# A change to a kernel

A Trainium2 kernel in Tile for eight cores. Each change is traced through the code before it is run; then its result is given, and at the end why.

## The inputs

From the reference program:

~~~python
D_MODEL = 1024
BATCH = 1
SEQ = 256
DEPTH = 2
CHUNK = 64
N_A_LAYERS = max(1, DEPTH // 2)
N_B_LAYERS = DEPTH - N_A_LAYERS
GLA_HEADS = 4
GLA_DK = D_MODEL // 2 // GLA_HEADS
GLA_DV = D_MODEL // GLA_HEADS
GLA_GATE_RANK = 16
GLA_GATE_TAU = 16.0
GLA_HK = GLA_HEADS * GLA_DK
GLA_HV = GLA_HEADS * GLA_DV
GLA_IN = 2 * GLA_HK + 2 * GLA_HV + GLA_GATE_RANK
DIFF_HEADS = 8
DIFF_DH = D_MODEL // (2 * DIFF_HEADS)
DIFF_DV = 2 * DIFF_DH
DIFF_QK = DIFF_HEADS * DIFF_DH
Q_BLOCK = 128
REL_BUCKETS = 32
REL_MAX_DIST = 128
MOE_GROUPS = 4
MOE_EXPERTS_PER_GROUP = 4
MOE_EXPERTS = MOE_GROUPS * MOE_EXPERTS_PER_GROUP
MOE_TOPK = 2
MOE_FF = D_MODEL // 2
DEEPNORM_ALPHA = (2.0 * DEPTH) ** 0.25
DEEPNORM_BETA = (8.0 * DEPTH) ** -0.25
LN_EPS = 1e-5
NEG_INF = -1e30
kernel_name = 'hybrid_gla_diffattn_hmoe_yoco'
_drawn_inputs = setup_float32
def setup_float32(seed: int = 0) -> dict:
    key = jax.random.key(0)
    ks = jax.random.split(key, 24)
    def nrm(k, shape, scale):
        return jax.random.normal(k, shape, jnp.float32) * scale
    D = D_MODEL
    return {
        'x': nrm(ks[0], (BATCH, SEQ, D), 1.0),
        'a_w_in': nrm(ks[1], (N_A_LAYERS, D, GLA_IN), D ** -0.5),
        'a_w_gate2': nrm(ks[2], (N_A_LAYERS, GLA_GATE_RANK, GLA_HK), GLA_GATE_RANK ** -0.5),
        'a_b_gate': nrm(ks[3], (N_A_LAYERS, GLA_HK), 0.1),
        'a_g_norm': 1.0 + nrm(ks[4], (N_A_LAYERS, GLA_HV), 0.02),
        'a_w_out': nrm(ks[5], (N_A_LAYERS, GLA_HV, D), GLA_HV ** -0.5 * DEEPNORM_BETA),
        'kv_w': nrm(ks[6], (D, 2 * DIFF_QK + DIFF_HEADS * DIFF_DV), D ** -0.5),
        'b_w_q': nrm(ks[7], (N_B_LAYERS, D, 2 * DIFF_QK), D ** -0.5),
        'b_lam_q1': nrm(ks[8], (N_B_LAYERS, DIFF_DH), 0.1),
        'b_lam_k1': nrm(ks[9], (N_B_LAYERS, DIFF_DH), 0.1),
        'b_lam_q2': nrm(ks[10], (N_B_LAYERS, DIFF_DH), 0.1),
        'b_lam_k2': nrm(ks[11], (N_B_LAYERS, DIFF_DH), 0.1),
        'b_g_sub': 1.0 + nrm(ks[12], (N_B_LAYERS, DIFF_DV), 0.02),
        'b_w_out': nrm(ks[13], (N_B_LAYERS, DIFF_HEADS * DIFF_DV, D), (DIFF_HEADS * DIFF_DV) ** -0.5 * DEEPNORM_BETA),
        'rel_table': nrm(ks[14], (REL_BUCKETS, DIFF_HEADS), 0.2),
        'moe_w_group': nrm(ks[15], (DEPTH, D, MOE_GROUPS), D ** -0.5),
        'moe_b_group': nrm(ks[16], (DEPTH, MOE_GROUPS), 0.01),
        'moe_w_router': nrm(ks[17], (DEPTH, D, MOE_EXPERTS), D ** -0.5),
        'moe_b_router': nrm(ks[18], (DEPTH, MOE_GROUPS, MOE_EXPERTS_PER_GROUP), 0.01),
        'moe_w_gate': nrm(ks[19], (DEPTH, MOE_EXPERTS, D, MOE_FF), D ** -0.5),
        'moe_w_up': nrm(ks[20], (DEPTH, MOE_EXPERTS, D, MOE_FF), D ** -0.5),
        'moe_w_down': nrm(ks[21], (DEPTH, MOE_EXPERTS, MOE_FF, D), MOE_FF ** -0.5 * DEEPNORM_BETA),
        'ln_g': 1.0 + nrm(ks[22], (DEPTH, 2, D), 0.02),
        'ln_b': nrm(ks[23], (DEPTH, 2, D), 0.02),
    }
def setup_float32(seed=0):
    import zlib
    import numpy as np
    out = dict(_drawn_inputs(seed))
    spreads = {}
    factors = {'a_b_gate': 4.601,
     'a_g_norm': 7.799,
     'b_lam_k1': 8.0,
     'b_lam_q2': 8.0,
     'b_g_sub': 8.0,
     'moe_b_group': 7.457,
     'moe_b_router': 7.872}
    for name, (base, spread) in spreads.items():
        noise = np.random.default_rng([zlib.crc32(name.encode()), seed]).standard_normal(out[name].shape)
        drawn = base * np.exp(spread * noise) if base else spread * noise
        out[name] = jnp.asarray(drawn.astype(out[name].dtype))
    for name, factor in factors.items():
        out[name] = (out[name] * factor).astype(out[name].dtype)
    return out
def setup_inputs():
    return {k: jnp.asarray(v).astype(jnp.bfloat16) for k, v in setup_float32(0).items()}
~~~

## The kernel

This version passes the check below. Parts that the changes do not touch are left out, as marked.

~~~python
import math
import numpy as np
import concourse.bass as bass
from concourse import mybir
BF = mybir.dt.bfloat16
F32 = mybir.dt.float32
I32 = mybir.dt.int32
ALU = mybir.AluOpType
ACT = mybir.ActivationFunctionType
AX = mybir.AxisListType
G = [list(range(8))]
R8 = ("core_a", "core_b", "hbm")
R4 = ("core_a", "core_b")
ALPHA = 4.0 ** 0.25
EPS = 1e-5
LAMBDA_INIT = 0.8 - 0.6 * math.exp(-0.3)
CAPS = (64, 96)
def input_shard_spec():
    return {
        "a_w_gate2": (None, None, R4),
        "a_b_gate": (None, R4),
        "a_g_norm": (None, R8),
        "a_w_out": (None, R8, None),
        "b_w_out": (None, R8, None),
        "rel_table": (None, R8),
        "moe_w_gate": (None, R8, None, None),
        "moe_w_up": (None, R8, None, None),
        "moe_w_down": (None, R8, None, None),
    }
def rel_bucket_of(rel):
    n = abs(rel)
    base = 16 if rel > 0 else 0
    if n < 8:
        return base + n
    large = 8
    for i, edge in enumerate(BUCKET_EDGES):
        if n >= edge:
            large = 9 + i
    return base + min(large, 15)
BUCKET_EDGES = (12, 16, 23, 32, 46, 64, 91)
C_ID, C_TRI, C_PRE, C_PM, C_U, C_CH, C_END = 0, 128, 256, 384, 512, 576, 578
B_E, B_SJ, B_END = 0, 384, 512
def token_key(p):
    return (p // 64) * 16 + p % 16
def pair_key(p):
    return (p // 32) * 16 + p % 16
def row_block():
    p = np.arange(128)
    rows = np.tile(np.concatenate([p, token_key(p), pair_key(p)])[None, :], (128, 1))
    cols = np.stack([p, p // 64 * 64, ((p // 16) % 4) * 32 + token_key(p), p % 16, p % 16 + 16, p // 64, token_key(p), pair_key(p)], 1)
    return np.concatenate([rows, cols], 1).astype(np.float32)
def short_block():
    c = np.zeros((32, B_END), np.float32)
    for idx in range(383):
        c[rel_bucket_of(idx - 255), B_E + idx] = 1.0
    p = np.arange(128)
    c[(p // 16) % 4, B_SJ + p] = 1.0
    return c
def kernel(tc, ins, outs):
# ... lines 60 to 69 left out
    with ExitStack() as es:
        sb = es.enter_context(tc.sbuf_pool(name="sb", bufs=1))
        wk_ = es.enter_context(tc.sbuf_pool(name="wk", bufs=2))
        ps = es.enter_context(tc.psum_pool(name="ps", bufs=7))
        pz = es.enter_context(tc.psum_pool(name="pz", bufs=1))
        dr = es.enter_context(tc.tile_pool(name="dr", bufs=1, space=bass.MemoryType.DRAM))
        def bank(dt=F32, cols=512):
            return ps.tile([128, cols], dt, name="bank", tag="bank")
        def T(name, shape, dt=BF):
            return sb.tile(shape, dt, name=name)
        def dma(after=None, **kw):
            d = tc.keep_in_program_order(nc.sync.dma_start(**kw))
            for g in after or ():
                tc.add_manual_dep(d.ins, g.ins.name, sync_dep)
            return d
# ... lines 85 to 92 left out
        def load_rw(l, put):
            for part, n in enumerate(("moe_w_group", "moe_w_router")):
                put(out=rwp[part][:, l], in_=ins[n][l].rearrange("(j c h) e -> c j (h e)", j=4, h=2))
        load_rw(0, nc.scalar.dma_start)
        sel = T("sel", [128, 128], F32)
        col = row[:, 0:128]
        def cmp(dst, src, k, op, mul=None):
            nc.vector.tensor_scalar(dst, src, sca[:, k:k + 1], mul, op0=op, **({} if mul is None else dict(op1=ALU.mult)))
        cmp(cst[:, C_ID:C_ID + 128], col, 0, ALU.is_equal)
# ... lines 102 to 147 left out
        def moe_pieces(l):
            out_ = []
            for e in range(2):
                for dst, n in ((ewg[l][e], "moe_w_gate"), (ewu[l][e], "moe_w_up")):
                    src = ins[n][l, e].rearrange("(k p) f -> p k f", p=128)
                    for h in range(2):
                        out_.append((dst[:, h * 4:(h + 1) * 4, :], src[:, h * 4:(h + 1) * 4, :]))
            for h in range(2):
                for e in range(2):
                    src = ins["moe_w_down"][l, e].rearrange("(k p) f -> p k f", p=128)
                    out_.append((ewd[l][e][:, :, h * 512:(h + 1) * 512], src[:, :, h * 512:(h + 1) * 512]))
            return out_
        pieces = [moe_pieces(l) for l in range(2)]
        def split(l, at, k):
            dst, src = pieces[l][at]
            pieces[l][at:at + 1] = [(dst[:, :k], src[:, :k]), (dst[:, k:], src[:, k:])]
        split(0, 6, 1)
        def load_pieces(l, n, after=None):
            for _ in range(n):
                dst, src = pieces[l].pop(0)
                dma(after, out=dst, in_=src)
        wqk = T("wqk", [128, 8, 4, 64])
        wav = T("wav", [128, 8, 128])
        kvw = ins["kv_w"][:, :].rearrange("(k p) f -> p k f", p=128)
        qw = ins["b_w_q"][0].rearrange("(k p) f -> p k f", p=128)
        def load_attn_qk(after=None):
            for i, (src, base) in enumerate(((qw, 0), (qw, 512), (kvw, 0), (kvw, 512))):
                dma(after, out=wqk[:, :, i, :], in_=src[:, :, bass.ds(pid_s * 64 + base, 64)])
        def load_attn_v(after=None):
            dma(after, out=wo[1][:], in_=ins["b_w_out"][0])
            dma(after, out=wav[:], in_=kvw[:, :, bass.ds(pid_s * 128 + 1024, 128)])
        load_pieces(0, 3)
        ones_bf = T("ones_bf", [128, 512])
        nc.vector.memset(ones_bf[:], 1.0)
        ones32 = T("ones32", [1, 128], F32)
# ... lines 183 to 187 left out
        copy_rr = [0]
        def evac(dst, src):
            copy_rr[0] ^= 1
            if copy_rr[0]:
                return nc.vector.tensor_copy(dst, src)
            return nc.scalar.copy(dst, src)
        mm = nc.tensor.matmul
        eps_t = T("eps_t", [128, 1], F32)
        nc.vector.memset(eps_t[:], EPS)
        scr = T("scr", [128, 1], F32)
        pinned = tc.keep_in_program_order
        order_dep = mybir.DependencyInfo(mybir.DependencyClass.NoSync, mybir.DependencyReason.DATA)
        def table(f, behind=None):
            a = nc.scalar.activation(scr[:], eps_t[:], f)
            gates["table"] = a
            if behind is None:
                pinned(a)
            else:
                tc.add_manual_dep(a.ins, behind.ins.name, order_dep)
        gates = {}
        def warm(n):
            b = bank()
            for _ in range(n):
                pinned(mm(b[:], lhsT=ones_bf[:, 0:128], rhs=ones_bf[:], start=True, stop=True))
# ... lines 212 to 259 left out
        td = dr.tile([128 * 384], BF, name="td")
        skew = td[127:127 + 128 * 383].rearrange("(p f) -> p f", p=128)
        nc.vector.tensor_tensor(kd[:], kp[:, 0:256], ek[:, 0:256], op=ALU.mult)
        S = T("S", [128, 3, 128], F32)
# ... lines 264 to 291 left out
        def ln_params(hf, put):
            for i, dst in enumerate((lng, lnb)):
                b = bank()
                pinned(mm(b[:], lhsT=sht[0:4, B_SJ:B_SJ + 128], rhs=lnp[:, i, hf * 2:hf * 2 + 2, :], start=True, stop=True))
                pinned(put(dst[:, hf * 2:hf * 2 + 2, :].rearrange("p a f -> p (a f)"), b[:]))
# ... lines 297 to 304 left out
        osq = T("osq", [128, 256])
        pinned(nc.scalar.activation(osq[:], op2[:, 0:256], ACT.Square))
        rstd = T("rstd", [128, 2], F32)
        rsd = T("rsd", [128, 2], F32)
        ybuf = T("ybuf", [128, 2, 1024])
        recv = T("recv", [128, 2, 1024])
        def outproj0():
            b = bank()
            for tt in range(2):
                pinned(mm(b[:, tt:tt + 1], lhsT=osq[:, tt * 128:(tt + 1) * 128], rhs=onesq[:, 0:1], start=True, stop=True))
            pinned(nc.scalar.copy(ssq[:], b[:, 0:2]))
            for t in range(2):
                for hf in range(2):
                    b = bank()
                    pinned(mm(b[:], lhsT=og[:, t * 128:(t + 1) * 128], rhs=wo[0][:, hf * 512:(hf + 1) * 512], start=True, stop=True))
                    dst = ybuf[:, t, hf * 512:(hf + 1) * 512]
                    if hf == 0:
                        v_ = pinned(nc.vector.tensor_copy(dst, b[:]))
                    else:
                        a_ = pinned(nc.scalar.copy(dst, b[:]))
            return v_, a_
# ... lines 326 to 328 left out
        alphaI = T("alphaI", [128, 128], F32)
# ... lines 330 to 336 left out
        def ln_columns():
            b = bank(BF, 1024)
            for l in range(2):
                for i in range(2):
                    for hf in range(2):
                        c = ((l * 2 + i) * 2 + hf) * 4
                        pinned(nc.tensor.transpose(b[:, c:c + 4], lnp[:, i, 2 * l, hf:256:2], ident[0:4, 0:4]))
                        half = slice(hf * 128, (hf + 1) * 128)
                        pinned(nc.tensor.transpose(b[:, 32 + c:36 + c], lnp[:, i, 2 * l, half], ident[0:4, 0:4]))
            pinned(nc.vector.tensor_copy(gbT[:].rearrange("p l i h j -> p (l i h j)"), b[:, 0:32]))
            pinned(nc.vector.tensor_copy(gbE[:].rearrange("p l i h j -> p (l i h j)"), b[:, 32:64]))
        def norm_evac(l, k, dst, src):
            g, b = (gbE[:, l, i, k % 2, k // 2:k // 2 + 1] for i in range(2))
            if k % 2 == 0:
                nc.vector.tensor_scalar(dst, src, g, b, op0=ALU.mult, op1=ALU.add)
            else:
                nc.scalar.activation(dst, src, ACT.Identity, scale=g, bias=b)
        def router_prep(l):
            for part, c0, w in ((0, 0, 4), (1, 4, 16)):
                pinned(nc.scalar.copy(rw[:, l, :, c0:c0 + w], rwp[part][:, l].rearrange("c j (h e) -> c (j h) e", h=2)))
            for hf in range(2):
                pinned(nc.vector.tensor_tensor(
                    rwg[:, l].rearrange("p (j h) e -> p h j e", h=2)[:, hf], rw[:, l].rearrange("p (j h) e -> p h j e", h=2)[:, hf],
                    gbT[:, l, 0, hf].unsqueeze(2).to_broadcast([128, 4, 20]), op=ALU.mult))
        def router_consts(l, b):
            pinned(mm(b[:, 20:40], lhsT=ones_bf[0:1, 0:128], rhs=rb[:, l, :], start=True, stop=False))
            for k in range(8):
                pinned(mm(b[:, 20:40], lhsT=gbT[:, l, 1, k % 2, k // 2:k // 2 + 1].to_broadcast([128, 128]), rhs=rw[:, l, k, :],
                          start=False, stop=(k == 7)))
            for k in range(8):
                pinned(mm(b[:, 0:20], lhsT=nones[:], rhs=rwg[:, l, k, :], start=(k == 0), stop=(k == 7)))
        def router_keep(l, b):
            pinned(nc.vector.tensor_copy(rc[:, l].rearrange("p a e -> p (a e)"), b[:, 0:40]))
        own = T("own", [128, 2, 64])
        nc.gpsimd.memset(own[:], 0.0)
        zero = T("zero", [128, 128])
        nc.gpsimd.memset(zero[:], 0.0)
        hi = float(np.float32(ALPHA).astype(ml_dtypes.bfloat16))
        mine = nc.vector.snap(pid_v * 16)
        for part, v in enumerate((hi, ALPHA - hi)):
            for u in range(2):
                nc.vector.tensor_scalar(own[:, part, u * 48:u * 48 + 16], ident[:, bass.ds(mine, 16)], v, None, op0=ALU.mult)
        def residual_x():
            b = pz.tile([128, 512], F32, name="zb")
            pinned(mm(b[:, 0:256], lhsT=zero[:], rhs=ones_bf[:, 0:256], start=True, stop=False))
            for part in range(2):
                for u in range(2):
                    for g in range(4):
                        c0 = (g % 2) * 512 + u * 256
                        pinned(mm(b[g * 32:(g + 1) * 32, 0:256], lhsT=own[:, part, u * 32:u * 32 + 32],
                                  rhs=x_sb[:, g // 2, c0:c0 + 256], start=False, stop=False, tile_position=(0, g * 32)))
            return b
        def residual(res):
            b = pz.tile([128, 512], F32, name="zb")
            pinned(mm(b[:, 0:256], lhsT=alphaI[:], rhs=res, start=True, stop=False))
            return b
        ROWS = ((0, 0), (0, 1), (1, 0), (1, 1))
        HALVES = ((0, 0), (1, 0), (0, 1), (1, 1))
        def to_owner(b, order, mode=0):
            with tc.collective(replica_groups=G, shared_outs=[recv[:], ssr[:]] if mode else [recv[:]], sems=2 if mode else 1) as cc:
                m = 0
                def small(src):
                    return cc.remote_dma_broadcast_einops(
                        ssr[:], src, remote_sem=cc.sems[1], rearrange="R (S i) t -> S (R i) t", sizes=dict(S=8, i=16))
                if mode == 1:
                    m = small(ssq[:])
                n = 0
                for k, (t, hf) in enumerate(order):
                    cols = slice(hf * 512, (hf + 1) * 512)
                    n += cc.remote_dma_broadcast_einops(
                        recv[:, t, cols], ybuf[:, t, cols], remote_sem=cc.sems[0],
                        rearrange="R (S i) f -> S (R i) f", sizes=dict(S=8, i=16))
                    if mode == 2 and k == 3:
                        m = small(rstd[:])
                if mode:
                    cc.wait_inc(cc.sems[1], m, acquire=[ssr[:]])
                r = ssr
                if mode == 1:
                    q = bank()
                    pinned(mm(q[:, 0:2], lhsT=pair[:], rhs=ssr[:], start=True, stop=True))
                    pinned(nc.scalar.activation(rsd[:], q[:, 0:2], ACT.Sqrt, bias=eps_t[:]))
                    pinned(nc.vector.reciprocal(rstd[:], rsd[:]))
                    r = rstd
                if mode:
                    for t in range(2):
                        pinned(nc.vector.tensor_scalar(cu0[:, t, :], cst[:, C_U:C_U + 64], r[:, t:t + 1], None, op0=ALU.mult))
                if mode == 1:
                    q = bank()
                    router_consts(0, q)
                    router_keep(0, q)
                    ln_params(0, nc.scalar.copy)
                cc.wait_inc(cc.sems[0], n, acquire=[recv[:]])
            for u in range(2):
                for g in range(4):
                    c0 = (g % 2) * 512 + u * 256
                    lhsT = cu0[:, g // 2, u * 32:u * 32 + 32] if mode else cst[:, C_U + u * 32:C_U + u * 32 + 32]
                    mm(b[g * 32:(g + 1) * 32, 0:256], lhsT=lhsT,
                       rhs=recv[:, g // 2, c0:c0 + 256], start=False, stop=(u == 1), tile_position=(0, g * 32))
            return b
        hb = T("hb", [128, 256])
        h32 = T("h32", [128, 256], F32)
        zf = T("zf", [128, 256], F32)
        zu = T("zu", [128, 256], F32)
        zs = T("zs", [128, 256], F32)
        st2 = T("st2", [128, 2], F32)
        lnt = T("lnt", [128, 4], F32)
        def owner_ln(i, b):
            z = b[:, 0:256]
            nc.scalar.activation(zs[:], z, ACT.Square, accum_out=st2[:, 1:2])
            nc.vector.tensor_scalar(zf[:], z, 1.0, 0.0, op0=ALU.mult, op1=ALU.add, accum_out=st2[:, 0:1])
            s = bank()
            mm(s[:, 0:2], lhsT=sel[:], rhs=st2[:], start=True, stop=True)
            if i == 1:
                warm(4)
            nvar, sd, rs = (lnt[:, k:k + 1] for k in range(3))
            mean = s[:, 0:1]
            nc.vector.tensor_scalar(nvar, mean, mean, s[:, 1:2], op0=ALU.mult, op1=ALU.subtract)
            sq = nc.scalar.activation(sd, nvar, ACT.Sqrt, bias=eps_t[:], scale=-1.0)
            gates["sq"] = sq
            if i < 3:
                table(ACT.Exp, sq)
                gates["exp"] = gates["table"]
            nc.vector.scalar_tensor_tensor(zu[:], zf[:], mean, lng[:, i, :], op0=ALU.subtract, op1=ALU.mult)
            nc.vector.reciprocal(rs, sd)
            gates["hb"] = nc.vector.scalar_tensor_tensor(hb[:], zu[:], rs, lnb[:, i, :], op0=ALU.mult, op1=ALU.add)
            if i < 3:
                nc.vector.scalar_tensor_tensor(h32[:], zu[:], rs, lnb[:, i, :], op0=ALU.mult, op1=ALU.add)
        hT = T("hT", [128, 2, 128])
        def transpose_h():
            b = bank(BF, 1024)
            for hf in range(2):
                nc.tensor.transpose(b[:, hf * 128:(hf + 1) * 128], hb[:, hf * 128:(hf + 1) * 128], cst[:, C_PM:C_PM + 128])
            gates["hT"] = pinned(nc.vector.tensor_copy(hT[:].rearrange("p h t -> p (h t)"), b[:, 0:256]))
        hall = T("hall", [128, 2, 1024])
        w2 = T("w2", [128, 2, 2], F32)
        cmb = T("cmb", [32, 16], F32)
        lnt2 = T("lnt2", [32, 4], F32)
        sel32 = T("sel32", [128, 32], F32)
        nc.gpsimd.tensor_copy(sel32[:].rearrange("p (t i) -> p t i", t=2), sel[:].rearrange("p (t j i) -> p t j i", t=2, j=4)[:, :, 0, :])
        zb = T("zb", [128, 256])
        router_out = [None, None]
        def norm_route(l, bz):
            i = 2 * l
            z = bz[:, 0:256]
            gates["zb"] = pinned(nc.vector.tensor_scalar(zb[:], z, 1.0, 0.0, op0=ALU.mult, op1=ALU.add, accum_out=st2[:, 0:1]))
            pinned(nc.scalar.activation(zs[:], z, ACT.Square, accum_out=st2[:, 1:2]))
            bt = bank(BF, 1024)
            for hf in range(2):
                pinned(nc.tensor.transpose(bt[:, hf * 128:(hf + 1) * 128], zb[:, hf:256:2], cst[:, C_PM:C_PM + 128]))
            pinned(nc.vector.tensor_copy(hT[:].rearrange("p h t -> p (h t)"), bt[:, 0:256]))
            s = bank()
            s2 = bank()
            pinned(mm(s2[0:32, 0:2], lhsT=sel32[:], rhs=st2[:], start=True, stop=True))
            pinned(mm(s[:, 0:2], lhsT=sel[:], rhs=st2[:], start=True, stop=True))
            b = bank()
            for j in range(4):
                for hf in range(2):
                    k = j * 2 + hf
                    pinned(mm(b[0:32, 0:20], lhsT=hT[:, hf, j * 32:(j + 1) * 32],
                              rhs=rwg[:, l, k, :], start=(k == 0), stop=(k == 7)))
            nvar, sd, rs = (lnt[:, k:k + 1] for k in range(3))
            mean = s[:, 0:1]
            nv2, sd2, rs2 = (lnt2[:, k:k + 1] for k in range(3))
            mean2 = s2[0:32, 0:1]
            pinned(nc.vector.tensor_scalar(nv2, mean2, mean2, s2[0:32, 1:2], op0=ALU.mult, op1=ALU.subtract))
            pinned(nc.vector.tensor_scalar(nvar, mean, mean, s[:, 1:2], op0=ALU.mult, op1=ALU.subtract))
            pinned(nc.scalar.activation(sd2, nv2, ACT.Sqrt, bias=eps_t[0:32], scale=-1.0))
            sq = pinned(nc.scalar.activation(sd, nvar, ACT.Sqrt, bias=eps_t[:], scale=-1.0))
            table(ACT.Exp, sq)
            u = wk_.tile([32, 20], F32, name="u")
            pinned(nc.vector.scalar_tensor_tensor(u[:], rc[0:32, l, 0], mean2, b[0:32, 0:20], op0=ALU.mult, op1=ALU.add))
            pinned(nc.vector.reciprocal(rs2, sd2))
            lg = wk_.tile([32, 20], F32, name="lg")
            pinned(nc.vector.scalar_tensor_tensor(lg[:], u[:], rs2, rc[0:32, l, 1], op0=ALU.mult, op1=ALU.add))
            pinned(nc.vector.reciprocal(rs, sd))
            gates["hb"] = pinned(nc.vector.tensor_scalar(hb[:], zb[:], mean, rs, op0=ALU.subtract, op1=ALU.mult))
            gm = wk_.tile([32, 8], F32, name="gm")
            ngm, gs, rg, nm, es_, rq = (gm[:, k:k + 1] for k in range(6))
            pinned(nc.vector.tensor_reduce(ngm, lg[:, 0:4], axis=AX.X, op=ALU.max, negate=True))
            with tc.collective(replica_groups=G, shared_outs=[hall[:], w2[:]], sems=2) as cc:
                n = 0
                for t in range(2):
                    n += cc.remote_dma_broadcast_einops(
                        hall[:, t, :], hb[t * 64:(t + 1) * 64, :], remote_sem=cc.sems[0],
                        repeat="R (j i) f -> S (R i) (j f)", sizes=dict(j=4, i=16, f=256))
                ge = wk_.tile([32, 4], F32, name="ge")
                pen = wk_.tile([32, 4], F32, name="pen")
                pinned(nc.vector.tensor_scalar(pen[:], lg[:, 0:4], ngm, 1e30, op0=ALU.add, op1=ALU.mult))
                em = wk_.tile([32, 16], F32, name="em")
                pinned(nc.vector.tensor_tensor(em[:].rearrange("p (g e) -> p g e", g=4), lg[:, 4:20].rearrange("p (g e) -> p g e", g=4),
                                               pen[:].unsqueeze(2).to_broadcast([32, 4, 4]), op=ALU.add))
                pinned(nc.vector.tensor_reduce(nm, em[:], axis=AX.X, op=ALU.max, negate=True))
                m8 = wk_.tile([32, 8], F32, name="m8")
                pinned(nc.vector.max(m8[:], em[:]))
                ex = wk_.tile([32, 16], F32, name="ex")
                router_out[1] = pinned(nc.scalar.activation(ex[:], em[:], ACT.Exp, bias=nm))
                pinned(nc.scalar.activation(ge[:], lg[:, 0:4], ACT.Exp, bias=ngm, accum_out=gs))
                ex2 = wk_.tile([32, 16], F32, name="ex2")
                gates["ex2"] = pinned(nc.vector.scalar_tensor_tensor(ex2[:], em[:], m8[:, 1:2], ex[:], op0=ALU.is_ge, op1=ALU.mult, accum_out=es_))
                pinned(nc.vector.reciprocal(rq, es_))
                pinned(nc.vector.reciprocal(rg, gs))
                gates["cmb"] = router_out[0] = pinned(nc.vector.tensor_scalar(cmb[:], ex2[:], rq, rg, op0=ALU.mult, op1=ALU.mult))
                if l == 0:
                    warm(9)
                else:
                    warm(9)
                m = cc.remote_dma_broadcast_einops(
                    w2[:], cmb[:], remote_sem=cc.sems[1],
                    rearrange="R (t i) (S e) -> S (R i) t e", sizes=dict(S=8, t=2, i=16, e=2))
                pinned(nc.vector.scalar_tensor_tensor(zu[:], z, mean, lng[:, i, :], op0=ALU.subtract, op1=ALU.mult))
                pinned(nc.vector.scalar_tensor_tensor(h32[:], zu[:], rs, lnb[:, i, :], op0=ALU.mult, op1=ALU.add))
                cc.wait_inc(cc.sems[0], n, acquire=[hall[:]])
                cc.wait_inc(cc.sems[1], m, acquire=[w2[:]])
        iota = row[:, 1:97]
        posm = T("posm", [128, 4], F32)
        w2h = T("w2h", [128, 4], F32)
        P_ = T("P_", [128, 2, 2 * 96])
        Pw = T("Pw", [128, 2, 2 * 96])
        PwT = T("PwT", [128, 2, 256])
        xe = xT
        hd = T("hd", [128, 2, 4, 128])
        tg = T("tg", [128, 2, 384], F32)
# ... lines 559 to 564 left out
        def moe_round(l):
            C = CAPS[l]
# ... lines 567 to 570 left out
            for t in range(2):
                pinned(nc.vector.tensor_tensor(Pv[:, t, :].rearrange("p (e s) -> p e s", e=2), it.unsqueeze(1).to_broadcast([128, 2, C]),
                                               posm[:, 2 * t:2 * t + 2].unsqueeze(2).to_broadcast([128, 2, C]), op=ALU.is_equal))
            nc.vector.tensor_scalar(w2h[:], w2[:].rearrange("p t e -> p (t e)"), 0.5, None, op0=ALU.mult)
            for t in range(2):
                nc.gpsimd.tensor_tensor(Pwv[:, t, :].rearrange("p (e s) -> p e s", e=2), Pv[:, t, :].rearrange("p (e s) -> p e s", e=2),
                                        w2h[:, 2 * t:2 * t + 2].unsqueeze(2).to_broadcast([128, 2, C]), op=ALU.mult)
            nc.vector.tensor_reduce(cnt_f[0:1, 0:1], cnt_src[-1][0:1, 4:6], axis=AX.X, op=ALU.max)
            nc.vector.tensor_copy(cnt_i[:], cnt_f[0:1, 0:1])
            kb = 512 // (2 * C)
            for q in range(8 // kb):
                b = bank()
                for kk in range(kb):
                    k = q * kb + kk
                    for t in range(2):
                        mm(b[:, kk * 2 * C:(kk + 1) * 2 * C], lhsT=hall[:, t, k * 128:(k + 1) * 128],
                           rhs=Pv[:, t, :], start=(t == 0), stop=(t == 1))
                for kk in range(kb):
                    norm_evac(l, q * kb + kk, xe[:, q * kb + kk, 0:2 * C], b[:, kk * 2 * C:(kk + 1) * 2 * C])
            for e in range(2):
                gb = []
                for w in (ewg[l][e], ewu[l][e]):
                    b = bank()
                    for m in range(4):
                        for k in range(8):
                            mm(b[:, m * C:(m + 1) * C], lhsT=w[:, k, m * 128:(m + 1) * 128], rhs=xe[:, k, e * C:(e + 1) * C],
                               start=(k == 0), stop=(k == 7))
                    gb.append(b[:, 0:4 * C])
                tgv, tuv = tg[:, e, 0:4 * C], tu[:, e, 0:4 * C]
                nc.scalar.activation(tgv, gb[0], ACT.Tanh, scale=0.5)
                nc.vector.scalar_tensor_tensor(tuv, tgv, 1.0, gb[0], op0=ALU.add, op1=ALU.mult)
                nc.vector.tensor_tensor(hd[:, e, :, 0:C], tuv.rearrange("p (m s) -> p m s", m=4),
# ... lines 603 to 632 left out
            for hf in range(2):
                for t in range(2):
                    b = bank()
                    cols = slice(hf * 512, (hf + 1) * 512)
                    if two:
                        mm(b[:], lhsT=PwT[:, 0, t * 128:(t + 1) * 128], rhs=ye[:, 0, cols], start=True, stop=True)
                    else:
                        for e in range(2):
                            mm(b[:], lhsT=PwT[0:C, e, t * 128:(t + 1) * 128], rhs=ye[0:C, e, cols], start=(e == 0), stop=(e == 1))
                    tail[t] = evac(ybuf[:, t, cols], b[:])
        def moe_dense(l):
            for t in range(2):
                b = bank(BF, 1024)
                for k in range(8):
                    nc.tensor.transpose(b[:, k * 128:(k + 1) * 128], hall[:, t, k * 128:(k + 1) * 128], ident)
                for k in range(8):
                    norm_evac(l, k, xe[:, k, t * 128:(t + 1) * 128], b[:, k * 128:(k + 1) * 128])
            tgd = tg[:].rearrange("p e s -> p (e s)")[:, 0:512]
            tud = tu[:].rearrange("p e s -> p (e s)")[:, 0:512]
            hdd = ye[:, 0, 0:512]
            for t in range(2):
                for e in range(2):
                    gb = []
                    for w in (ewg[l][e], ewu[l][e]):
                        b = bank()
                        for k in range(8):
                            mm(b[:], lhsT=xe[:, k, t * 128:(t + 1) * 128], rhs=w[:, k, :], start=(k == 0), stop=(k == 7))
                        gb.append(b)
                    nc.scalar.activation(tgd, gb[0][:], ACT.Tanh, scale=0.5)
                    nc.vector.scalar_tensor_tensor(tud, tgd, 1.0, gb[0][:], op0=ALU.add, op1=ALU.mult)
                    nc.vector.scalar_tensor_tensor(hdd, tud, w2h[:, 2 * t + e:2 * t + e + 1], gb[1][:], op0=ALU.mult, op1=ALU.mult)
                    b = bank(BF, 1024)
                    for m in range(4):
                        nc.tensor.transpose(b[:, m * 128:(m + 1) * 128], hdd[:, m * 128:(m + 1) * 128], ident)
                    evac(hd[:, e, :, :].rearrange("p m s -> p (m s)"), b[:, 0:512])
                for hf in range(2):
                    b = bank()
                    for e in range(2):
                        for m in range(4):
                            mm(b[:], lhsT=hd[:, e, m, :], rhs=ewd[l][e][:, m, hf * 512:(hf + 1) * 512],
                               start=(e + m == 0), stop=(e + m == 4))
                    evac(hall[:, t, hf * 512:(hf + 1) * 512], b[:])
            nc.gpsimd.tensor_copy(ybuf[:], hall[:])
        def moe(l, loads):
            C = CAPS[l]
            w2f = w2[:].rearrange("p t e -> p (t e)")
            mask = wk_.tile([128, 4], BF, name="mask")
# ... lines 680 to 689 left out
            moe_round(l)
            z = residual(h32[:])
            loads(tuple(tail.values()))
            n = nc.values_load(cnt_i[0:1, 0:1], engines=(mybir.EngineType.PE, mybir.EngineType.DVE, mybir.EngineType.Activation, mybir.EngineType.Pool),
                               min_val=0, max_val=256)
            with tc.If(n > C):
                moe_dense(l)
            nc.scalar.activation(scr[:], ybuf[:, 1, 1023:1024], ACT.Sqrt, bias=eps_t[:], scale=0.0)
            return z
        gs_ = outproj0()
        load_pieces(0, 3, gs_)
        z = residual_x()
        ln_columns()
        router_prep(0)
        to_owner(z, ROWS, 1)
        norm_route(0, z)
        load_pieces(0, 1, (gates["hb"],))
        load_pieces(0, 6, (gates["ex2"],))
        dma(out=td[:].rearrange("(p f) -> p f", p=128), in_=trow[:])
        load_attn_qk()
        for i, n in enumerate(("b_lam_q1", "b_lam_k1", "b_lam_q2", "b_lam_k2")):
            dma(out=lamv[:, i, :], in_=ins[n][:, :])
        dma(out=gsub[:], in_=ins["b_g_sub"][:, :].rearrange("o p -> p o"))
        dma(out=Bt[0:64, 0:192], in_=skew[0:64, 0:192])
        dma(out=Bt[64:128, :], in_=skew[64:128, 0:256])
        def loads0(g):
            load_pieces(1, 1, g)
            load_rw(1, dma)
            load_attn_v(g)
# ... lines 719 to 736 left out
        for t in range(2):
            K = 128 * (t + 1)
# ... lines 739 to 743 left out
        lb = pz.tile([128, 512], F32, name="zb")
# ... lines 745 to 748 left out
        with tc.collective(replica_groups=G, shared_outs=[hTa[:]], sems=1) as cc:
            n = cc.remote_dma_broadcast_einops(hTa[:], hT[:].rearrange("p h t -> p (h t)"), remote_sem=cc.sems[0], repeat="R p f -> S p R f")
            cc.wait_inc(cc.sems[0], n, acquire=[hTa[:]])
        hv = hTa[:].rearrange("p r (h j t i) -> p h j t r i", h=2, t=2, j=4)
        def hblk(k):
            return hv[:, k % 2, k // 2]
# ... lines 755 to 775 left out
        obs = [None, None]
        def heads(t):
            obs[t] = [bank(), bank()]
            for ob in obs[t]:
                for kk in range(t + 1):
                    pinned(mm(ob[:, 0:128], lhsT=va[:, kk, :], rhs=wT[:, t + kk, :], start=(kk == 0), stop=(kk == t)))
        for t in (1, 0):
            for sc in range(2):
                K = 128 * (t + 1)
# ... lines 785 to 788 left out
        for t in (1, 0):
            K = 128 * (t + 1)
            bs = sb_[2 * t:2 * t + 2]
            st = wk_.tile([128, 6], F32, name="st")
            pb = wk_.tile([128, 512], BF, name="pb")
# ... lines 794 to 798 left out
            dg = wk_.tile([128, 2, 128], BF, name="dg")
            nc.vector.tensor_scalar(dg[:, 0, :], ident, st[:, 4:5], None, op0=ALU.mult)
            last_dg = nc.vector.tensor_scalar(dg[:, 1, :], ident, st[:, 5:6], lam, op0=ALU.mult, op1=ALU.mult)
            if t == 1:
                va_copy = nc.vector.tensor_copy(va[:].rearrange("p t v -> p (t v)"), vb[:, 0:256])
                tc.add_manual_dep(va_copy.ins, last_dg.ins.name, order_dep)
# ... lines 805 to 809 left out
            if t == 1:
                nc.vector.tensor_copy(wT[:, 1:3, :].rearrange("p a b -> p (a b)"), b[:, 0:K])
            else:
                tb0 = b
            if t == 1:
                heads(1)
        table(ACT.Sqrt, last_exp)
        sb2 = bank()
        outs1 = {}
        def rows(t):
            cols = slice(t * 128, (t + 1) * 128)
            pinned(nc.vector.tensor_scalar(og[:, cols], obs[t][0][:, 0:128], gs2[:, 0:1], None, op0=ALU.mult))
            pinned(nc.scalar.activation(osq[:, cols], obs[t][1][:, 0:128], ACT.Square))
        def project(t, hf):
            b = outs1[t, hf] = bank()
            pinned(mm(b[:], lhsT=og[:, t * 128:(t + 1) * 128], rhs=wo[1][:, hf * 512:(hf + 1) * 512], start=True, stop=True))
        def keep(t, hf, put):
            return pinned(put(ybuf[:, t, hf * 512:(hf + 1) * 512], outs1[t, hf][:]))
        rows(1)
        pinned(nc.vector.tensor_copy(wT[:, 0, :], tb0[:, 0:128]))
        project(1, 0)
        heads(0)
        project(1, 1)
        g0 = keep(1, 0, nc.scalar.copy)
        rows(0)
        g1 = keep(1, 1, nc.scalar.copy)
        project(0, 0)
        project(0, 1)
        for t in (1, 0):
            pinned(mm(sb2[:, t:t + 1], lhsT=osq[:, t * 128:(t + 1) * 128], rhs=onesq2[:, 0:1], start=True, stop=True))
        keep(0, 0, nc.vector.tensor_copy)
        keep(0, 1, nc.scalar.copy)
        pinned(nc.scalar.activation(rsd[:], sb2[:, 0:2], ACT.Sqrt, bias=eps_t[:]))
        gs_ = (pinned(nc.vector.reciprocal(rstd[:], rsd[:])),)
        router_keep(1, lb)
        z = residual(h32[:])
        load_pieces(1, 2, gs_)
        to_owner(z, ((1, 0), (1, 1), (0, 0), (0, 1)), 2)
        norm_route(1, z)
        load_pieces(1, 3, (gates["ex2"],))
        z = moe(1, lambda g: None)
        to_owner(z, HALVES)
        owner_ln(3, z)
        ov = out[0].rearrange("(t p) d -> t p d", p=128)
        with tc.collective(replica_groups=G, shared_outs=[hall[:]], sems=2) as cc:
            ns = [cc.remote_dma_broadcast_einops(
                hall[:, t, :], hb[t * 64:(t + 1) * 64, :], remote_sem=cc.sems[t],
                repeat="R (j i) f -> S (R i) (j f)", sizes=dict(j=4, i=16, f=256)) for t in range(2)]
            for t in range(2):
                cc.wait_inc(cc.sems[t], ns[t], acquire=[hall[:, t, :]])
        for t in range(2):
            nc.sync.dma_start(out=ov[t], in_=hall[:, t, :])
~~~

## The check

Each version is built for the chip and then run in the instruction-level simulator with its race detector on. The run must end, and the outputs must be finite and agree with the reference within bounds. A version can fail by a data race, a semaphore race, a deadlock, NaN or inf, wrong values, a read of memory that it has not written, or a refusal by the build. The simulator fills memory that was never written with NaN and refuses most reads of bytes that still belong to an earlier tile. Tile gives a tile its slot at its first write; tiles of one tag take their slots in the order in which the code first writes them, while other ready work may be reordered; a deadlock over slots is found when the kernel is built. The race detector takes semaphore waits and drains, with what follows from them, as order. Queue order serves between TensorE's matmuls and transposes, except in the row-tile case below; on another engine it does not order a compute instruction's write after an earlier compute instruction's read, whatever the distance. It also counts as data races, when nothing orders them, two engines on one PSUM bank and 32-partition quadrant, reads included; two matmuls from different row tiles of one tiling mode into one bank and quadrant; and two Pool instructions in which different Q7 cores both read or both write the same 16 partitions, the cores being counted from each operand's start partition. A wait on an engine's compute instruction covers its earlier compute instructions. Most reads of SBUF or PSUM bytes last written under another tensor's name are refused, padding included.

## Change 1, to the kernel above

~~~diff
--- before.py
+++ after.py
@@ -161,7 +161,9 @@
         def split(l, at, k):
             dst, src = pieces[l][at]
             pieces[l][at:at + 1] = [(dst[:, :k], src[:, :k]), (dst[:, k:], src[:, k:])]
-        split(0, 6, 1)
+        split(0, 6, 3)
+        split(0, 6, 2)
+        split(0, 3, 1)
         def load_pieces(l, n, after=None):
             for _ in range(n):
                 dst, src = pieces[l].pop(0)
@@ -176,7 +178,7 @@
         def load_attn_v(after=None):
             dma(after, out=wo[1][:], in_=ins["b_w_out"][0])
             dma(after, out=wav[:], in_=kvw[:, :, bass.ds(pid_s * 128 + 1024, 128)])
-        load_pieces(0, 3)
+        load_pieces(0, 4)
         ones_bf = T("ones_bf", [128, 512])
         nc.vector.memset(ones_bf[:], 1.0)
         ones32 = T("ones32", [1, 128], F32)
@@ -345,9 +347,9 @@
                         pinned(nc.tensor.transpose(b[:, 32 + c:36 + c], lnp[:, i, 2 * l, half], ident[0:4, 0:4]))
             pinned(nc.vector.tensor_copy(gbT[:].rearrange("p l i h j -> p (l i h j)"), b[:, 0:32]))
             pinned(nc.vector.tensor_copy(gbE[:].rearrange("p l i h j -> p (l i h j)"), b[:, 32:64]))
-        def norm_evac(l, k, dst, src):
+        def norm_evac(l, k, dst, src, on_vector):
             g, b = (gbE[:, l, i, k % 2, k // 2:k // 2 + 1] for i in range(2))
-            if k % 2 == 0:
+            if on_vector:
                 nc.vector.tensor_scalar(dst, src, g, b, op0=ALU.mult, op1=ALU.add)
             else:
                 nc.scalar.activation(dst, src, ACT.Identity, scale=g, bias=b)
@@ -377,7 +379,8 @@
             for u in range(2):
                 nc.vector.tensor_scalar(own[:, part, u * 48:u * 48 + 16], ident[:, bass.ds(mine, 16)], v, None, op0=ALU.mult)
         def residual_x():
-            b = pz.tile([128, 512], F32, name="zb")
+            return residual_x1(pz.tile([128, 512], F32, name="zb")), residual_x1(bank())
+        def residual_x1(b):
             pinned(mm(b[:, 0:256], lhsT=zero[:], rhs=ones_bf[:, 0:256], start=True, stop=False))
             for part in range(2):
                 for u in range(2):
@@ -387,12 +390,13 @@
                                   rhs=x_sb[:, g // 2, c0:c0 + 256], start=False, stop=False, tile_position=(0, g * 32)))
             return b
         def residual(res):
-            b = pz.tile([128, 512], F32, name="zb")
+            return residual_to(pz.tile([128, 512], F32, name="zb"), res)
+        def residual_to(b, res):
             pinned(mm(b[:, 0:256], lhsT=alphaI[:], rhs=res, start=True, stop=False))
             return b
         ROWS = ((0, 0), (0, 1), (1, 0), (1, 1))
         HALVES = ((0, 0), (1, 0), (0, 1), (1, 1))
-        def to_owner(b, order, mode=0):
+        def to_owner(bs, order, mode=0):
             with tc.collective(replica_groups=G, shared_outs=[recv[:], ssr[:]] if mode else [recv[:]], sems=2 if mode else 1) as cc:
                 m = 0
                 def small(src):
@@ -406,7 +410,7 @@
                     n += cc.remote_dma_broadcast_einops(
                         recv[:, t, cols], ybuf[:, t, cols], remote_sem=cc.sems[0],
                         rearrange="R (S i) f -> S (R i) f", sizes=dict(S=8, i=16))
-                    if mode == 2 and k == 3:
+                    if mode == 2 and k == 2:
                         m = small(rstd[:])
                 if mode:
                     cc.wait_inc(cc.sems[1], m, acquire=[ssr[:]])
@@ -426,13 +430,11 @@
                     router_keep(0, q)
                     ln_params(0, nc.scalar.copy)
                 cc.wait_inc(cc.sems[0], n, acquire=[recv[:]])
-            for u in range(2):
-                for g in range(4):
+            for b, u, g in ((b, u, g) for b in bs for u in range(2) for g in range(4)):
                     c0 = (g % 2) * 512 + u * 256
                     lhsT = cu0[:, g // 2, u * 32:u * 32 + 32] if mode else cst[:, C_U + u * 32:C_U + u * 32 + 32]
                     mm(b[g * 32:(g + 1) * 32, 0:256], lhsT=lhsT,
                        rhs=recv[:, g // 2, c0:c0 + 256], start=False, stop=(u == 1), tile_position=(0, g * 32))
-            return b
         hb = T("hb", [128, 256])
         h32 = T("h32", [128, 256], F32)
         zf = T("zf", [128, 256], F32)
@@ -441,8 +443,8 @@
         st2 = T("st2", [128, 2], F32)
         lnt = T("lnt", [128, 4], F32)
         def owner_ln(i, b):
-            z = b[:, 0:256]
-            nc.scalar.activation(zs[:], z, ACT.Square, accum_out=st2[:, 1:2])
+            z, z2 = (x[:, 0:256] for x in b)
+            nc.scalar.activation(zs[:], z2, ACT.Square, accum_out=st2[:, 1:2])
             nc.vector.tensor_scalar(zf[:], z, 1.0, 0.0, op0=ALU.mult, op1=ALU.add, accum_out=st2[:, 0:1])
             s = bank()
             mm(s[:, 0:2], lhsT=sel[:], rhs=st2[:], start=True, stop=True)
@@ -471,15 +473,17 @@
         w2 = T("w2", [128, 2, 2], F32)
         cmb = T("cmb", [32, 16], F32)
         lnt2 = T("lnt2", [32, 4], F32)
+        mhalf = T("mhalf", [128, 1], F32)
+        nc.gpsimd.memset(mhalf[:], -0.5)
         sel32 = T("sel32", [128, 32], F32)
         nc.gpsimd.tensor_copy(sel32[:].rearrange("p (t i) -> p t i", t=2), sel[:].rearrange("p (t j i) -> p t j i", t=2, j=4)[:, :, 0, :])
         zb = T("zb", [128, 256])
         router_out = [None, None]
         def norm_route(l, bz):
             i = 2 * l
-            z = bz[:, 0:256]
+            z, z2 = (x[:, 0:256] for x in bz)
             gates["zb"] = pinned(nc.vector.tensor_scalar(zb[:], z, 1.0, 0.0, op0=ALU.mult, op1=ALU.add, accum_out=st2[:, 0:1]))
-            pinned(nc.scalar.activation(zs[:], z, ACT.Square, accum_out=st2[:, 1:2]))
+            pinned(nc.scalar.activation(zs[:], z2, ACT.Square, accum_out=st2[:, 1:2]))
             bt = bank(BF, 1024)
             for hf in range(2):
                 pinned(nc.tensor.transpose(bt[:, hf * 128:(hf + 1) * 128], zb[:, hf:256:2], cst[:, C_PM:C_PM + 128]))
@@ -487,44 +491,44 @@
             s = bank()
             s2 = bank()
             pinned(mm(s2[0:32, 0:2], lhsT=sel32[:], rhs=st2[:], start=True, stop=True))
-            pinned(mm(s[:, 0:2], lhsT=sel[:], rhs=st2[:], start=True, stop=True))
             b = bank()
             for j in range(4):
                 for hf in range(2):
                     k = j * 2 + hf
                     pinned(mm(b[0:32, 0:20], lhsT=hT[:, hf, j * 32:(j + 1) * 32],
                               rhs=rwg[:, l, k, :], start=(k == 0), stop=(k == 7)))
+            pinned(mm(s[:, 0:2], lhsT=sel[:], rhs=st2[:], start=True, stop=True))
             nvar, sd, rs = (lnt[:, k:k + 1] for k in range(3))
             mean = s[:, 0:1]
             nv2, sd2, rs2 = (lnt2[:, k:k + 1] for k in range(3))
             mean2 = s2[0:32, 0:1]
             pinned(nc.vector.tensor_scalar(nv2, mean2, mean2, s2[0:32, 1:2], op0=ALU.mult, op1=ALU.subtract))
-            pinned(nc.vector.tensor_scalar(nvar, mean, mean, s[:, 1:2], op0=ALU.mult, op1=ALU.subtract))
-            pinned(nc.scalar.activation(sd2, nv2, ACT.Sqrt, bias=eps_t[0:32], scale=-1.0))
-            sq = pinned(nc.scalar.activation(sd, nvar, ACT.Sqrt, bias=eps_t[:], scale=-1.0))
+            sq = pinned(nc.scalar.activation(sd2, nv2, ACT.Sqrt, bias=eps_t[0:32], scale=-1.0))
             table(ACT.Exp, sq)
             u = wk_.tile([32, 20], F32, name="u")
             pinned(nc.vector.scalar_tensor_tensor(u[:], rc[0:32, l, 0], mean2, b[0:32, 0:20], op0=ALU.mult, op1=ALU.add))
             pinned(nc.vector.reciprocal(rs2, sd2))
             lg = wk_.tile([32, 20], F32, name="lg")
             pinned(nc.vector.scalar_tensor_tensor(lg[:], u[:], rs2, rc[0:32, l, 1], op0=ALU.mult, op1=ALU.add))
-            pinned(nc.vector.reciprocal(rs, sd))
-            gates["hb"] = pinned(nc.vector.tensor_scalar(hb[:], zb[:], mean, rs, op0=ALU.subtract, op1=ALU.mult))
+            pinned(nc.vector.tensor_scalar(nvar, mean, mean, s[:, 1:2], op0=ALU.mult, op1=ALU.subtract))
+            pinned(nc.vector.tensor_scalar(sd, nvar, -1.0, EPS, op0=ALU.mult, op1=ALU.add))
+            pinned(nc.gpsimd.tensor_tensor(rs, sd, mhalf[:], op=ALU.pow))
             gm = wk_.tile([32, 8], F32, name="gm")
             ngm, gs, rg, nm, es_, rq = (gm[:, k:k + 1] for k in range(6))
             pinned(nc.vector.tensor_reduce(ngm, lg[:, 0:4], axis=AX.X, op=ALU.max, negate=True))
+            ge = wk_.tile([32, 4], F32, name="ge")
+            pen = wk_.tile([32, 4], F32, name="pen")
+            pinned(nc.vector.tensor_scalar(pen[:], lg[:, 0:4], ngm, 1e30, op0=ALU.add, op1=ALU.mult))
+            em = wk_.tile([32, 16], F32, name="em")
+            pinned(nc.vector.tensor_tensor(em[:].rearrange("p (g e) -> p g e", g=4), lg[:, 4:20].rearrange("p (g e) -> p g e", g=4),
+                                           pen[:].unsqueeze(2).to_broadcast([32, 4, 4]), op=ALU.add))
+            gates["hb"] = pinned(nc.vector.tensor_scalar(hb[:], zb[:], mean, rs, op0=ALU.subtract, op1=ALU.mult))
             with tc.collective(replica_groups=G, shared_outs=[hall[:], w2[:]], sems=2) as cc:
                 n = 0
                 for t in range(2):
                     n += cc.remote_dma_broadcast_einops(
                         hall[:, t, :], hb[t * 64:(t + 1) * 64, :], remote_sem=cc.sems[0],
                         repeat="R (j i) f -> S (R i) (j f)", sizes=dict(j=4, i=16, f=256))
-                ge = wk_.tile([32, 4], F32, name="ge")
-                pen = wk_.tile([32, 4], F32, name="pen")
-                pinned(nc.vector.tensor_scalar(pen[:], lg[:, 0:4], ngm, 1e30, op0=ALU.add, op1=ALU.mult))
-                em = wk_.tile([32, 16], F32, name="em")
-                pinned(nc.vector.tensor_tensor(em[:].rearrange("p (g e) -> p g e", g=4), lg[:, 4:20].rearrange("p (g e) -> p g e", g=4),
-                                               pen[:].unsqueeze(2).to_broadcast([32, 4, 4]), op=ALU.add))
                 pinned(nc.vector.tensor_reduce(nm, em[:], axis=AX.X, op=ALU.max, negate=True))
                 m8 = wk_.tile([32, 8], F32, name="m8")
                 pinned(nc.vector.max(m8[:], em[:]))
@@ -548,7 +552,7 @@
                 cc.wait_inc(cc.sems[0], n, acquire=[hall[:]])
                 cc.wait_inc(cc.sems[1], m, acquire=[w2[:]])
         iota = row[:, 1:97]
-        posm = T("posm", [128, 4], F32)
+        posm = T("posm", [128, 4])
         w2h = T("w2h", [128, 4], F32)
         P_ = T("P_", [128, 2, 2 * 96])
         Pw = T("Pw", [128, 2, 2 * 96])
@@ -577,7 +581,7 @@
                                         w2h[:, 2 * t:2 * t + 2].unsqueeze(2).to_broadcast([128, 2, C]), op=ALU.mult)
             nc.vector.tensor_reduce(cnt_f[0:1, 0:1], cnt_src[-1][0:1, 4:6], axis=AX.X, op=ALU.max)
             nc.vector.tensor_copy(cnt_i[:], cnt_f[0:1, 0:1])
-            kb = 512 // (2 * C)
+            kb = 2
             for q in range(8 // kb):
                 b = bank()
                 for kk in range(kb):
@@ -586,7 +590,7 @@
                         mm(b[:, kk * 2 * C:(kk + 1) * 2 * C], lhsT=hall[:, t, k * 128:(k + 1) * 128],
                            rhs=Pv[:, t, :], start=(t == 0), stop=(t == 1))
                 for kk in range(kb):
-                    norm_evac(l, q * kb + kk, xe[:, q * kb + kk, 0:2 * C], b[:, kk * 2 * C:(kk + 1) * 2 * C])
+                    norm_evac(l, q * kb + kk, xe[:, q * kb + kk, 0:2 * C], b[:, kk * 2 * C:(kk + 1) * 2 * C], q % 2 == 0)
             for e in range(2):
                 gb = []
                 for w in (ewg[l][e], ewu[l][e]):
@@ -646,7 +650,7 @@
                 for k in range(8):
                     nc.tensor.transpose(b[:, k * 128:(k + 1) * 128], hall[:, t, k * 128:(k + 1) * 128], ident)
                 for k in range(8):
-                    norm_evac(l, k, xe[:, k, t * 128:(t + 1) * 128], b[:, k * 128:(k + 1) * 128])
+                    norm_evac(l, k, xe[:, k, t * 128:(t + 1) * 128], b[:, k * 128:(k + 1) * 128], t == 0)
             tgd = tg[:].rearrange("p e s -> p (e s)")[:, 0:512]
             tud = tu[:].rearrange("p e s -> p (e s)")[:, 0:512]
             hdd = ye[:, 0, 0:512]
@@ -695,9 +699,9 @@
             with tc.If(n > C):
                 moe_dense(l)
             nc.scalar.activation(scr[:], ybuf[:, 1, 1023:1024], ACT.Sqrt, bias=eps_t[:], scale=0.0)
-            return z
+            return z, residual_to(bank(), h32[:])
         gs_ = outproj0()
-        load_pieces(0, 3, gs_)
+        load_pieces(0, 4, gs_)
         z = residual_x()
         ln_columns()
         router_prep(0)
@@ -816,10 +820,15 @@
         table(ACT.Sqrt, last_exp)
         sb2 = bank()
         outs1 = {}
+        osc = T("osc", [128, 128])
         def rows(t):
             cols = slice(t * 128, (t + 1) * 128)
             pinned(nc.vector.tensor_scalar(og[:, cols], obs[t][0][:, 0:128], gs2[:, 0:1], None, op0=ALU.mult))
-            pinned(nc.scalar.activation(osq[:, cols], obs[t][1][:, 0:128], ACT.Square))
+            if t == 1:
+                pinned(nc.scalar.activation(osq[:, cols], obs[t][1][:, 0:128], ACT.Square))
+            else:
+                pinned(nc.vector.tensor_copy(osc[:], obs[t][1][:, 0:128]))
+                pinned(nc.vector.tensor_tensor(osq[:, cols], osc[:], osc[:], op=ALU.mult))
         def project(t, hf):
             b = outs1[t, hf] = bank()
             pinned(mm(b[:], lhsT=og[:, t * 128:(t + 1) * 128], rhs=wo[1][:, hf * 512:(hf + 1) * 512], start=True, stop=True))
@@ -834,15 +843,15 @@
         rows(0)
         g1 = keep(1, 1, nc.scalar.copy)
         project(0, 0)
-        project(0, 1)
         for t in (1, 0):
             pinned(mm(sb2[:, t:t + 1], lhsT=osq[:, t * 128:(t + 1) * 128], rhs=onesq2[:, 0:1], start=True, stop=True))
+        project(0, 1)
         keep(0, 0, nc.vector.tensor_copy)
+        pinned(nc.scalar.activation(rsd[:], sb2[:, 0:2], ACT.Sqrt, bias=eps_t[:]))
         keep(0, 1, nc.scalar.copy)
-        pinned(nc.scalar.activation(rsd[:], sb2[:, 0:2], ACT.Sqrt, bias=eps_t[:]))
         gs_ = (pinned(nc.vector.reciprocal(rstd[:], rsd[:])),)
         router_keep(1, lb)
-        z = residual(h32[:])
+        z = residual(h32[:]), residual_to(bank(), h32[:])
         load_pieces(1, 2, gs_)
         to_owner(z, ((1, 0), (1, 1), (0, 0), (0, 1)), 2)
         norm_route(1, z)
@@ -851,11 +860,12 @@
         to_owner(z, HALVES)
         owner_ln(3, z)
         ov = out[0].rearrange("(t p) d -> t p d", p=128)
-        with tc.collective(replica_groups=G, shared_outs=[hall[:]], sems=2) as cc:
+        parts = [(t, slice(c * 512, (c + 1) * 512), slice(t * 64 + c * 32, t * 64 + c * 32 + 32)) for t in range(2) for c in range(2)]
+        with tc.collective(replica_groups=G, shared_outs=[hall[:]], sems=4) as cc:
             ns = [cc.remote_dma_broadcast_einops(
-                hall[:, t, :], hb[t * 64:(t + 1) * 64, :], remote_sem=cc.sems[t],
-                repeat="R (j i) f -> S (R i) (j f)", sizes=dict(j=4, i=16, f=256)) for t in range(2)]
-            for t in range(2):
-                cc.wait_inc(cc.sems[t], ns[t], acquire=[hall[:, t, :]])
-        for t in range(2):
-            nc.sync.dma_start(out=ov[t], in_=hall[:, t, :])
+                hall[:, t, cols], hb[rows, :], remote_sem=cc.sems[k],
+                repeat="R (j i) f -> S (R i) (j f)", sizes=dict(j=2, i=16, f=256)) for k, (t, cols, rows) in enumerate(parts)]
+            for k, (t, cols, rows) in enumerate(parts):
+                cc.wait_inc(cc.sems[k], ns[k], acquire=[hall[:, t, cols]])
+        for k, (t, cols, rows) in enumerate(parts):
+            (nc.sync if k % 2 == 0 else nc.scalar).dma_start(out=ov[t][:, cols], in_=hall[:, t, cols])
~~~

### Trace

1. The hunks, in order.
- `split`: three splits of `pieces[0]`; load counts go from 3,3,1,6 to 4,4,1,6.
- `norm_evac`: the engine is chosen by an argument, per bank `q` or per `t`.
- `residual_x` and `residual`: each gives a second PSUM copy of z, in tag `bank`. `to_owner` fills both and returns nothing.
- `to_owner` mode 2: `small(rstd[:])` moves from k 3 to k 2.
- `owner_ln`, `norm_route`: Square reads the second copy.
- `norm_route`: `mhalf`, a Pool `pow` for `rs`, the `s` matmul after `b`, and `pen`/`em`/`hb` reordered.
- `posm` becomes bf16; `kb = 2`.
- `moe` returns a pair.
- `rows(0)` squares on VectorE through `osc`; the `sb2` matmul and `rsd` move up.
- Final gather: four parts, four semaphores, two output queues.

2. Are all weight pieces loaded? `moe_pieces(0)` gives 12: gate/up halves at 0..7 and down at 8..11. `split(0, 6, 3)` turns piece 6 (4 k-rows) into 3+1, `split(0, 6, 2)` turns the 3 into 2+1, and `split(0, 3, 1)` turns piece 3 into 1+3. That makes 15, and the loads are 4+4+1+6 = 15. The slices `dst[:, :k]` and `src[:, :k]` cut the same k axis. `pieces[1]` is untouched.

3. Does `kb = 2` fit a bank? At C = 64, kk covers columns 0..127 and 128..255. At C = 96 it covers 0..191 and 192..383. Both are under 512. `8 // kb` is 4, with q = 0..3 covering k = 0..7. The group of kk = 0 is complete before kk = 1's `start` clears the bank's bits, and only bits are cleared, so its data stay. Each bank now has one evacuating engine, and `g, b` still index by k. In `moe_dense` k runs 0..7 with the engine by `t`, also one engine per bank.

4. Is the second z correct? `residual_x1` opens with a zero matmul over 128 partitions and 256 columns, `start=True`, which sets the bits. The `own` matmuls then accumulate. In `to_owner` the loop `for b in bs for u in range(2) for g in range(4)` gives 16 matmuls, first (z, 0, 0), middle (z2, 0, 0), last (z2, 1, 3). Each uses `start=False` and `tile_position=(0, g * 32)`. The row tile is 0 throughout, so only column tiles differ, in disjoint quadrants. The Trainium skill's PSUM page states that accumulation follows the has_written bits; no other `start` lands in either bank meanwhile, since live tiles have separate banks.

5. Can holding z2 in the seven-slot tag block? At layer 0, first writes after z2 are `ln_columns`, `q`, `q`, two in `ln_params`, then `bt`: seven with z2. `s2` is the eighth; even in strict rotation it waits for the Square that reads z2. That Square needs only the `to_owner` matmuls, which are earlier on TensorE. No cycle forms.
At layer 1, z2 is written after `router_keep(1, lb)`. The earlier banks are emptied by pinned copies that need nothing after it on TensorE.
In `moe`, `residual_to(bank(), h32[:])` follows the `If`; its bank is first written after the dense branch, and `h32` is rewritten only in the following `owner_ln`.

6. Does some caller still use `to_owner`'s return or a single z? Printed calls discard the return, and `owner_ln(3, z)` and `norm_route(·, z)` receive pairs. The calls for layer 0's second norm are left out, so they are not judged; `moe` itself now returns a pair.

7. Does the single `zb` slot in `pz` still rotate? `residual` passes `pz.tile(..., name="zb")` directly with the same name. Release of the old z comes after the `zu` instruction of `norm_route`, before `moe`'s residual. Unchanged.

8. Is the new `rs` right? `nvar` is mean² − E[z²], so `sd` = −nvar + EPS = variance + eps, and `rs` = sd^−0.5, the earlier reciprocal of the square root. Columns 0, 1, 2 of `lnt` are distinct. `mhalf` is written by a Pool memset on all 128 partitions before any use. The `pow` has SBUF operands only, as Pool requires, and Q7 cores keep to their own partitions with every operand starting at 0. The DVE→Pool→DVE dependencies are tile accesses, which get semaphores. The Trainium skill does not say whether Pool accepts `pow` with two tensors; that remains a build risk.

9. Is the new order in `norm_route` acyclic? TensorE runs transposes, s2, eight b matmuls, s. VectorE runs zb, hT, nv2, u, rs2, lg, nvar, sd, then `ngm`, `pen`, `em`, `hb`. u needs b and nv2 needs s2; nvar needs s, which needs nothing later. ScalarE runs Square, sd2, and the Exp table after `sq`. `pen` is written after `ngm`, and `em` reads `pen` and `lg`, both earlier. `ge` is still written later inside the collective, before any read. The read of z by VectorE and of z2 by ScalarE fall in two banks, so no collision.

10. Does bf16 `posm` lose a slot number? There are 256 tokens, and bf16 holds integers exactly up to 256. Slots compared are 1..96 from `row[:, 1:97]`. Rounding cannot bring a larger count down to 96. The lines that write `posm` are left out; the printed read is a plain `tensor_tensor` compare, not an accumulation.

11. Mode 2 send: `rstd` is written by the reciprocal before `to_owner`. k takes 0..3, so k == 2 fires once and `m` is set before `cc.wait_inc(cc.sems[1], m, ...)`. The later (0,1) chunk waits on its ScalarE copy.

12. `rows(0)`: `osc` is written in full by `tensor_copy` from obs[0][1], then squared into `osq[:, 0:128]`. Both SBUF inputs start at partition 0, so the VectorE cross-quadrant hang cannot apply. Rounding before the square adds about 2^-8 relative per element, averaged over 128 terms. The `sb2` matmuls read `osq` of t = 1 (ScalarE) and t = 0 (VectorE), both earlier. `rsd` reads both written columns, and the ScalarE table is already Sqrt. `project(0, 1)` needs a bank; obs[1] and `tb0` are free by then.

13. Final gather: parts are (0, 0:512, rows 0:32), (0, 512:1024, 32:64), (1, 0:512, 64:96), (1, 512:1024, 96:128). Before, row t·64 + j·16 + i went to columns j·256. With c = 1, local j = 0,1 is old j = 2,3 and columns 512.. match. Shapes are 32 × 256 out to 128 × 512. Each part has its own semaphore and its own acquired region, and each output DMA reads exactly that region. `rows` is rebound only after its last call.

14. Space grows by `mhalf` and `osc`, a few hundred bytes per partition; the total cannot be formed.

15. No step reached a failure. The riskiest access is the second z copy, whose `start=False` matmuls accumulate on the bits set by the opening `start=True` matmul in `residual_x1` or `residual_to`. The residual doubts are Pool `pow` legality and the unseen writers of `posm`. The forecast is that the version passes.

Verdict before the run: it passes the check (chance of passing: 85 in 100).

### Result

The version passed the check.

## Why change 1 passed

A near version deadlocked:

~~~text
concourse.bass_interp.DeadlockException: Deadlock detected!
Tile bank_884 (needed by I-883, BassTileConditionalBlock from kernel.py::699) is waiting for a slot of tag 'bank' (without tag= or offset=, a tile's tag is its name) of pool 'ps' (bufs=7); only 1 of that tag's slots is held (by bank_862), but this control-flow block can't start until as many are free as its body uses.
If the tiles on a line above must be live at the same time, raise bufs= for their tag or give some of them another tag.
Core 0, ins I-1067, InstActivation from kernel.py::701 deadlocked waiting for instruction I-1066, InstTensorCopy from kernel.py::679 to complete in instruction I-1067
[cut]
~~~

From that version to this one:

~~~diff
--- before.py
+++ after.py
@@ -391,8 +391,8 @@
             return b
         def residual(res):
-            bs = pz.tile([128, 512], F32, name="zb"), bank()
-            for b in bs:
-                pinned(mm(b[:, 0:256], lhsT=alphaI[:], rhs=res, start=True, stop=False))
-            return bs
+            return residual_to(pz.tile([128, 512], F32, name="zb"), res)
+        def residual_to(b, res):
+            pinned(mm(b[:, 0:256], lhsT=alphaI[:], rhs=res, start=True, stop=False))
+            return b
         ROWS = ((0, 0), (0, 1), (1, 0), (1, 1))
         HALVES = ((0, 0), (1, 0), (0, 1), (1, 1))
@@ -700,5 +700,5 @@
                 moe_dense(l)
             nc.scalar.activation(scr[:], ybuf[:, 1, 1023:1024], ACT.Sqrt, bias=eps_t[:], scale=0.0)
-            return z
+            return z, residual_to(bank(), h32[:])
         gs_ = outproj0()
         load_pieces(0, 4, gs_)
@@ -852,5 +852,5 @@
         gs_ = (pinned(nc.vector.reciprocal(rstd[:], rsd[:])),)
         router_keep(1, lb)
-        z = residual(h32[:])
+        z = residual(h32[:]), residual_to(bank(), h32[:])
         load_pieces(1, 2, gs_)
         to_owner(z, ((1, 0), (1, 1), (0, 0), (0, 1)), 2)
~~~

The fragile place is where `moe` allocates the second copy of z. Around it stands `with tc.If(n > C): moe_dense(l)`, and the message states the builder's rule: the control-flow block cannot start until as many `bank` slots are free as its body uses.

`moe_dense` calls `bank` 18 times: 2 for the transposes of `hall`, 12 in the four (t, e) trips, 4 for the down products. The pool has `bufs=7`. The message says one held slot is too many, so the block needs all seven.

In the near version `residual` took both `pz.tile` and `bank()`. `moe` calls `residual(h32[:])` before the `If`, so z2 held a slot; the message says that only one slot is held, so z2 is `bank_862`. Its last reader, a Square on `z2`, comes after the `If`, on `ybuf` values sent after it. The block waits for the slot, and the slot for work behind the block. The scr activation waits behind it on an InstTensorCopy, likely `nc.gpsimd.tensor_copy(ybuf[:], hall[:])`.

Here `residual` takes only the `pz` slot, another pool, and `return z, residual_to(bank(), h32[:])` takes the bank after the block. The call before layer 1's `to_owner` keeps an early `bank()`, but `norm_route`'s Square reads it before `moe(1, ...)` reaches its `If`.

On a chip. No chip run of this version is shown, and a pass in the simulator leaves that open.

The trace in hindsight. The forecast was right. Step 5 reached the deciding line, "`residual_to(bank(), h32[:])` follows the `If`", but gave no rule for why that order matters; step 15 named accumulation bits, not slots, as the riskiest point.

Step 5 is false in "`h32` is rewritten only in the following `owner_ln`": `norm_route` also writes it, and `owner_ln(3, z)` does not, because of `if i < 3`. After `moe(1, ...)` no printed line rewrites it. Step 1 is false in that `residual` gives a second copy of z: it returns the `pz` tile alone, and its callers take the second copy with `residual_to(bank(), h32[:])`, which is exactly what separates this version from the near one.

The counts of 15 pieces, seven first writes and 16 matmuls hold. The pass settles, for the build and simulator, the doubt in step 8 about `pow` on Pool, and that the unseen `posm` writers in step 10 are acceptable. Step 6 left the unprinted callers open, and the pass closes them.

To carry over. When a change gives a tile a longer life or a new place near a `tc.If`, count the slots of its tag that the block's body uses (here all seven) and check that as many are left beside any tile of that tag that the body does not use and that a read or write placed after the block holds across it.
